# A change to a kernel

A Trainium2 kernel in raw Bass. Each change is traced through the code before it is run; then its result is given, and at the end why.

## The inputs

From the reference program:

~~~python
D_MODEL = 2048
BATCH = 1
SEQ = 256
DEPTH = 1
D_MIX = D_MODEL
ATTN_HEADS = 8
HEAD_DIM = 128
D_ATTN = ATTN_HEADS * HEAD_DIM
SGU_GROUPS = 8
SGU_GROUP_DIM = (D_MIX - D_ATTN) // SGU_GROUPS
D_SGU = SGU_GROUPS * SGU_GROUP_DIM
D_IN = 3 * D_ATTN + 2 * D_SGU
MOBA_BLOCK = 256
MOBA_TOPK = 3
Q_CHUNK = 32
SGU_CHUNK = 128
D_FF = 5632
EPS = 1e-6
NEG_INF = -1e30
kernel_name = 'hymba_moba_sgu_macaron'
_drawn_inputs = setup_inputs
def setup_inputs(seed: int = 0) -> dict:
    key = jax.random.key(seed)
    ks = jax.random.split(key, 20)
    n = lambda k, shape, s: jax.random.normal(k, shape, jnp.float32) * s
    gain = lambda k, shape: 1.0 + 0.05 * jax.random.normal(k, shape, jnp.float32)
    L = DEPTH
    return {
        'x': n(ks[0], (BATCH, SEQ, D_MODEL), 1.0),
        'ffn1_norm': gain(ks[1], (L, D_MODEL)),
        'ffn1_w_gate': n(ks[2], (L, D_MODEL, D_FF), D_MODEL ** -0.5),
        'ffn1_w_up': n(ks[3], (L, D_MODEL, D_FF), D_MODEL ** -0.5),
        'ffn1_w_down': n(ks[4], (L, D_FF, D_MODEL), D_FF ** -0.5),
        'mix_norm': gain(ks[5], (L, D_MODEL)),
        'w_in': n(ks[6], (L, D_MODEL, D_IN), D_MODEL ** -0.5),
        'q_norm': gain(ks[7], (L, HEAD_DIM)),
        'k_norm': gain(ks[8], (L, HEAD_DIM)),
        'sgu_ln_gain': gain(ks[9], (L, D_SGU)),
        'sgu_ln_bias': n(ks[10], (L, D_SGU), 0.02),
        'sgu_w_spatial': n(ks[11], (L, SGU_GROUPS, SGU_CHUNK, SGU_CHUNK), 0.5 * SGU_CHUNK ** -0.5),
        'sgu_b_spatial': 1.0 + 0.1 * jax.random.normal(ks[12], (L, SGU_GROUPS, SGU_CHUNK), jnp.float32),
        'attn_out_gain': gain(ks[13], (L, D_ATTN)),
        'sgu_out_gain': gain(ks[14], (L, D_SGU)),
        'w_out': n(ks[15], (L, D_MIX, D_MODEL), D_MIX ** -0.5),
        'ffn2_norm': gain(ks[16], (L, D_MODEL)),
        'ffn2_w_gate': n(ks[17], (L, D_MODEL, D_FF), D_MODEL ** -0.5),
        'ffn2_w_up': n(ks[18], (L, D_MODEL, D_FF), D_MODEL ** -0.5),
        'ffn2_w_down': n(ks[19], (L, D_FF, D_MODEL), D_FF ** -0.5),
    }
def setup_inputs(seed=0):
    import zlib
    import numpy as np
    out = dict(_drawn_inputs(seed))
    spreads = {}
    factors = {'sgu_ln_gain': 7.062, 'sgu_ln_bias': 34.419, 'ffn2_norm': 3.972}
    for name, (base, spread) in spreads.items():
        noise = np.random.default_rng([zlib.crc32(name.encode()), seed]).standard_normal(out[name].shape)
        drawn = base * np.exp(spread * noise) if base else spread * noise
        out[name] = __import__('jax').numpy.asarray(drawn.astype(out[name].dtype))
    for name, factor in factors.items():
        out[name] = (out[name] * factor).astype(out[name].dtype)
    return out
~~~

## The kernel

This version passes the check below. Parts that the changes do not touch are left out, as marked.

~~~python
from contextlib import ExitStack
import concourse.bass as bass
from concourse import mybir
ALU = mybir.AluOpType
ACT = mybir.ActivationFunctionType
AXX = mybir.AxisListType.X
F32 = mybir.dt.float32
F32R = mybir.dt.float32r
P = 128
NCOL = 512
TOK = 2
D = 2048
DFF = 5632
HEADS = 8
HD = 128
DATT = HEADS * HD
SGU_G = 8
KT = D // P
FT = DFF // P
CHUNKS = DFF // NCOL
XG = D // NCOL
PG = (3 * DATT + 2 * DATT) // NCOL
RAW = 4
SPL = 4
EPS = 1e-6
SCALE = float(HD) ** -0.5
NEG = -1e30
HALVES_D = [(2 * j, 2) for j in range(KT // 2)]
HALVES_F = [(11 * (j // 6) + 2 * (j % 6), 1 if j % 6 == 5 else 2) for j in range(24)]
assert sum(n for _, n in HALVES_F) == FT and D % P == 0
ND, NF = len(HALVES_D), len(HALVES_F)
GU0 = [0, 0]
DN0 = [0, 0]
GU0[0] = 0
DN0[0] = GU0[0] + CHUNKS * 2 * ND
IN0 = DN0[0] + XG * NF
OUT0 = IN0 + PG * ND
GU0[1] = OUT0 + XG * ND
DN0[1] = GU0[1] + CHUNKS * 2 * ND
assert all(h % (2 * RAW) == 0 for h in GU0 + DN0 + [IN0, OUT0])
TX0 = 0
TA = [TX0 + 2 * XG, 0]
TY1 = TA[0] + 2 * CHUNKS
TWS = TY1 + 2 * XG
TQK = TWS + 2
TP = TQK + 8
TAT = TP + HEADS
TSG = TAT + 4
TY2 = TSG + 4
TA[1] = TY2 + 2 * XG
SX0 = 0
SA = [SX0 + 2 * XG, 0]
SY1 = SA[0] + 2 * CHUNKS
SAT = SY1 + 2 * XG
SSG = SAT + 4
SY2 = SSG + 4
SA[1] = SY2 + 2 * XG
ROOTS = ["ffn1", "mix", "qk0", "qk1", "qk2", "qk3", "ln0", "attn", "ln1", "sgu", "ffn2"]
V_FFN1, V_MIX, V_FFN2, V_ATT, V_SGU, V_Q, V_K, V_BS = 0, 16, 32, 48, 56, 64, 65, 66
NVEC = 74
def build(nc, x, ffn1_norm, ffn1_w_gate, ffn1_w_up, ffn1_w_down, mix_norm, w_in, q_norm, k_norm,
# ... lines 62 to 66 left out
    x_rows = x[0].rearrange("(t p) d -> p t d", p=P)
    out_rows = out[0].rearrange("(t p) d -> p t d", p=P)
    with ExitStack() as ctx:
        def sb(name, shape, dt=F32, where=ctx):
            return where.enter_context(nc.sbuf_tensor(name, shape, dt))
        def sem(name):
            return ctx.enter_context(nc.semaphore(name))
        x_sb = sb("x_sb", [P, TOK, D])
        xt_hi = sb("xt_hi", [P, KT, TOK * P], F32R)
        xt_lo = sb("xt_lo", [P, KT, TOK * P], F32R)
        raw = sb("raw", [P, RAW, 4 * NCOL])
        w_hi = sb("w_hi", [P, SPL, 2 * NCOL], F32R)
        w_lo = sb("w_lo", [P, SPL, 2 * NCOL], F32R)
        stage = sb("stage", [P, TOK, NCOL])
        ident = sb("ident", [P, P])
        vec = sb("vec", [P, NVEC])
        stats = sb("stats", [P, TOK, XG, 6])
# ... lines 84 to 109 left out
            at2_hi = sb("at2_hi", [P, FT, TOK * P], F32R, ffn)
            at2_lo = sb("at2_lo", [P, FT, TOK * P], F32R, ffn)
        at_hi, at_lo = [at1_hi, at2_hi], [at1_lo, at2_lo]
        vec_rows = stage[0:NVEC, 0, 0:P]
        ws_raw = kt[:, 0:4, :].rearrange("p a (b s) -> p (a b) s", s=P)
        ln_rows = kt[:, :, :].rearrange("p h t -> p (h t)").rearrange("p (a c) -> p a c", a=2)
        gate_ps = ctx.enter_context(nc.psum_tensor("gate_ps", [P, TOK, NCOL], F32))
        up_ps = ctx.enter_context(nc.psum_tensor("up_ps", [P, TOK, NCOL], F32))
        y_ps = ctx.enter_context(nc.psum_tensor("y_ps", [P, TOK, NCOL], F32))
        turn_ps = ctx.enter_context(nc.psum_tensor("turn_ps", [P, 2, NCOL], F32))
# ... lines 120 to 125 left out
        y_done, x_ready = sem("y_done"), sem("x_ready")
        x_saved = sem("x_saved")
        turn_full = sem("turn_full")
        turn_high = sem("turn_high")
        turned = sem("turned")
        vec_landed, x_landed = sem("vec_landed"), [sem(f"x_landed{g}") for g in range(XG)]
        ident_ready, vec_turned, vec_ready = sem("ident_ready"), sem("vec_turned"), sem("vec_ready")
        pool_step, dve_step = sem("pool_step"), sem("dve_step")
        ms_ready, root_ready = sem("ms_ready"), sem("root_ready")
# ... lines 135 to 141 left out
        mixed_done, mixed_taken = sem("mixed_done"), sem("mixed_taken")
        gated_u = sem("gated_u")
        out_landed = [sem(f"out_landed{t}") for t in range(TOK)]
        def sum_done(eng, done, group, last_half, t):
            if t == 0:
                eng.wait_ge(done, group + 1)
            else:
                eng.wait_ge(split_used, last_half + 1)
# ... lines 150 to 153 left out
        def _(sp):
            def load(weights, col, halves, piece, j, first=False):
                k0 = halves[2 * j][0]
                n = halves[2 * j][1] + halves[2 * j + 1][1]
                if not first:
                    sp.wait_ge(lo_ready, 2 * piece - 2 * RAW + 2)
                src = weights[k0 * P:(k0 + n) * P, col].rearrange("(k p) n -> p k n", p=P)
                dst = raw[:, j % RAW, 0:n * NCOL].rearrange("p (k n) -> p k n", n=NCOL)
                sp.dma_start(dst, src).then_inc(raw_landed[j % RAW], 16)
            def gate_up(f, c, first=False):
                piece = GU0[f] // 2 + c * ND
                for j in range(ND // 2):
                    load(w_gate[f], bass.ts(c, NCOL), HALVES_D, piece + j, j, first)
                for j in range(ND // 2):
                    load(w_up[f], bass.ts(c, NCOL), HALVES_D, piece + ND // 2 + j, j)
            def groups(weights, halves, start, n, shift=0):
                with sp.Fori(0, n) as g:
                    for j in range(len(halves) // 2):
# ... lines 172 to 180 left out
            with sp.Fori(0, CHUNKS) as c:
                gate_up(1, c)
            groups(w_down[1], HALVES_F, DN0[1], XG)
        @block.tensor
        def _(pe):
            def half(n, j, k0, kn, lhs_hi, lhs_lo, dst, last_k, done, free=None):
                pe.wait_ge(lo_ready, n + 1)
                for t in range(TOK):
                    if free is not None:
                        pe.wait_ge(free[0], free[1] + t + 1)
                    for k in range(k0, k0 + kn):
                        hi = w_hi[:, j % SPL, (k - k0) * NCOL:(k - k0 + 1) * NCOL]
                        lo = w_lo[:, j % SPL, (k - k0) * NCOL:(k - k0 + 1) * NCOL]
                        a_hi = lhs_hi[:, k, t * P:(t + 1) * P]
                        a_lo = lhs_lo[:, k, t * P:(t + 1) * P]
                        pe.matmul(dst[:, t, :], a_hi, hi, start=(k == 0), stop=False)
                        pe.matmul(dst[:, t, :], a_hi, lo, start=False, stop=False)
                        mm = pe.matmul(dst[:, t, :], a_lo, hi, start=False, stop=(k == last_k))
                    if k == last_k and t == 0:
                        mm.then_inc(done, 1)
                mm.then_inc(split_used, 1)
            def turn_stage(u, ready, value):
                pe.wait_ge(ready, value)
                for b in range(2):
                    pe.wait_ge(turned, u + b - 1)
                    for kk in range(2):
                        for t in range(TOK):
                            mm = pe.transpose(turn_ps[:, b, kk * 256 + t * P:kk * 256 + (t + 1) * P],
                                              stage[:, t, (2 * b + kk) * P:(2 * b + kk + 1) * P], ident[:, :])
                    mm.then_inc(turn_full, 1)
            def gate_up(f, c, job, free=True, need=None):
                n = GU0[f] + c * 2 * ND
                for j, (k0, kn) in enumerate(HALVES_D):
                    if need and k0 in need:
                        pe.wait_ge(turned, need[k0])
                    half(n + j, j, k0, kn, xt_hi, xt_lo, gate_ps, KT - 1, gate_done,
                         (gate_taken, 2 * (CHUNKS * f + c - 1)) if free and j == 0 else None)
                    if j == 1:
                        job()
                for j, (k0, kn) in enumerate(HALVES_D):
                    half(n + ND + j, j, k0, kn, xt_hi, xt_lo, up_ps, KT - 1, up_done,
                         (gated_ready, 2 * (CHUNKS * f + c - 1)) if free and j == 0 else None)
            def turn_gated(f, c):
                turn_stage(TA[f] + 2 * c, gated_ready, 2 * (CHUNKS * f + c) + 2)
            def down(f, g, job, first=False):
                n = DN0[f] + g * NF
                for j, (k0, kn) in enumerate(HALVES_F):
                    if first and k0 + kn > FT - 4:
                        pe.wait_ge(turned, TA[f] + 2 * CHUNKS)
                    half(n + j, j, k0, kn, at_hi[f], at_lo[f], y_ps, FT - 1, y_done,
                         (x_ready, 2 * (2 * XG * f + g - 1)) if j == 0 and not first else None)
                    if j == 1:
                        job()
            def ffn(f):
                if f:
                    gate_up(f, 0, lambda: turn_stage(TY2 + 2 * (XG - 1), x_ready, 4 * XG), free=False,
                            need={0: TY2 + 2 * (XG - 1), (XG - 1) * 4: TY2 + 2 * XG})
                else:
                    gate_up(f, 0, lambda: None, free=False, need={k: TX0 + k // 2 + 2 for k in range(0, KT, 4)})
                with pe.Fori(1, CHUNKS) as c:
                    gate_up(f, c, lambda: turn_gated(f, c - 1))
                down(f, 0, lambda: turn_gated(f, CHUNKS - 1), first=True)
                with pe.Fori(1, XG) as g:
                    down(f, g, (lambda: None) if f else
                         (lambda: turn_stage(TY1 + 2 * (g - 1), x_ready, 2 * (2 * XG * f + g - 1) + 2)))
            pe.wait_ge(ident_ready, 2)
            pe.wait_ge(vec_landed, 16 * 8)
            pe.transpose(y_ps[:, 0, 0:NVEC], vec_rows, ident[0:NVEC, 0:NVEC]).then_inc(vec_turned, 1)
            for g in range(XG):
                pe.wait_ge(x_landed[g], 16)
                for b in range(2):
                    u = TX0 + 2 * g + b
                    if u >= 2:
                        pe.wait_ge(turned, u - 1)
                    for kk in range(2):
                        k = 4 * g + 2 * b + kk
                        for t in range(TOK):
                            mm = pe.transpose(turn_ps[:, b, kk * 256 + t * P:kk * 256 + (t + 1) * P],
                                              x_sb[:, t, k * P:(k + 1) * P], ident[:, :])
                    mm.then_inc(turn_full, 1)
            ffn(0)
            def turn_blocks(u, blocks):
                pe.wait_ge(turned, u - 1)
                for i, blk in enumerate(blocks):
                    mm = pe.transpose(turn_ps[:, u % 2, i * P:(i + 1) * P], blk, ident[:, :])
                mm.then_inc(turn_full, 1)
            def turn_rows(u, src, tiles):
                turn_blocks(u, [src[:, t, k * P:(k + 1) * P] for k in tiles for t in range(TOK)])
            def turn_ws():
# ... lines 270 to 337 left out
            def out_group(g, job, first=False):
                for j, (k0, kn) in enumerate(HALVES_D):
                    if first and k0 in (0, KT // 2, KT // 2 + 4):
                        pe.wait_ge(turned, {0: TAT + 4, KT // 2: TSG + 2, KT // 2 + 4: TSG + 4}[k0])
                    if first and j == 0:
                        pe.wait_ge(mixed_taken, 4)
                    half(OUT0 + g * ND + j, j, k0, kn, mt_hi, mt_lo, y_ps, KT - 1, y_done,
                         (x_ready, 2 * (XG + g - 1)) if j == 0 and not first else None)
                    job(j)
# ... lines 347 to 350 left out
            ffn(1)
        @block.scalar
        def _(act):
            def round_high(n, j, kn, uses, first=False):
                slot = (j // 2) % RAW
                if j % 2 == 0:
                    act.wait_ge(raw_landed[slot], 16 * uses + 16)
                if not first:
                    act.wait_ge(split_used, n - SPL + 1)
                act.activation(w_hi[:, j % SPL, 0:kn * NCOL],
                               raw[:, slot, (j % 2) * 2 * NCOL:((j % 2) * 2 + kn) * NCOL],
                               ACT.Copy).then_inc(hi_ready, 1)
            def split_x(u, k, row, dst, tiles=2):
                act.wait_ge(turn_full, u + 1)
                for kk in range(2):
                    ins = act.activation(dst[:, bass.ds(k + kk, 1), :] if not isinstance(k, int) else dst[:, k + kk, :],
# ... lines 367 to 372 left out
            def split_group(u0, g, row, dst):
                for b in range(2):
                    bank_of[0] = b
                    split_x(u0 + b, 4 * g + 2 * b, row, dst)
            def split_gated(f, c):
                for b in range(2):
                    act.wait_ge(turn_full, TA[f] + 2 * c + b + 1)
                    act.activation(at_hi[f][:, bass.ds(4 * c + 2 * b, 2), :],
                                   turn_ps[:, b, :].rearrange("p (k t) -> p k t", k=2),
                                   ACT.Copy).then_inc(turn_high, 1)
            def silu(f, c):
                for t in range(TOK):
                    sum_done(act, gate_done, CHUNKS * f + c, GU0[f] + 2 * ND * c + ND - 1, t)
                    act.activation(stage[:, t, :], gate_ps[:, t, :], ACT.Silu,
                                   scale=root[:, ROOTS.index(["ffn1", "ffn2"][f]), t:t + 1]).then_inc(gate_taken, 1)
            def gate_up(f, c, job, first=False):
                n = GU0[f] + c * 2 * ND
                uses = GU0[f] // (2 * RAW) + c * 2
                for j, (_, kn) in enumerate(HALVES_D):
                    round_high(n + j, j, kn, uses, first and j < SPL)
                    if j == 5:
                        job()
                for j, (_, kn) in enumerate(HALVES_D):
                    round_high(n + ND + j, j, kn, uses + 1)
                    if j == 2:
                        silu(f, c)
            def down(f, g, job):
                for j, (_, kn) in enumerate(HALVES_F):
                    round_high(DN0[f] + g * NF + j, j, kn, DN0[f] // (2 * RAW) + g * 3 + j // (2 * RAW))
                    if j == 5:
                        job()
            def ffn(f):
                if f:
                    def job():
                        split_group(TY2 + 2 * (XG - 1), XG - 1, V_FFN2, xt_hi)
                        act.wait_ge(x_saved, 2 * XG)
                        act.wait_ge(root_ready, ROOTS.index("ffn2") + 1)
                    gate_up(1, 0, job)
                else:
                    gate_up(0, 0, lambda: act.wait_ge(root_ready, 1), first=True)
                with act.Fori(1, CHUNKS) as c:
                    gate_up(f, c, lambda: split_gated(f, c - 1))
                down(f, 0, lambda: split_gated(f, CHUNKS - 1))
                with act.Fori(1, XG) as g:
                    down(f, g, (lambda: None) if f else (lambda: split_group(TY1 + 2 * (g - 1), g - 1, V_MIX, xt_hi)))
            r = 0
            for src in (ffn1_norm, mix_norm, ffn2_norm, attn_out_gain, sgu_out_gain, q_norm, k_norm):
                rows = src[0].rearrange("(k p) -> k p", p=P)
                act.dma_start(vec_rows[r:r + rows.shape[0], :], rows).then_inc(vec_landed, 16)
                r += rows.shape[0]
            act.dma_start(vec_rows[r:r + SGU_G, :], sgu_b_spatial[0]).then_inc(vec_landed, 16)
            for g in range(XG):
                act.dma_start(x_sb[:, :, g * NCOL:(g + 1) * NCOL],
                              x_rows[:, :, g * NCOL:(g + 1) * NCOL]).then_inc(x_landed[g], 16)
            act.wait_ge(vec_ready, 1)
            for g in range(XG):
                split_group(TX0 + 2 * g, g, V_FFN1, xt_hi)
            ffn(0)
            root_mix = root[:, ROOTS.index("mix"), :]
            def take(g):
                dst = [q_sb, k_sb, v_sb, k_sb, None][g // 2]
                c = (g % 2) * NCOL
                if g == 9:
                    act.wait_ge(gated_u, 2)
                for t in range(TOK):
                    sum_done(act, proj_done, g, IN0 + ND * g + ND - 1, t)
# ... lines 439 to 446 left out
            def split_mixed(u, k, row):
                bank_of[0] = u % 2
                act.wait_ge(turn_full, u + 1)
                for kk in range(2):
                    ins = act.activation(mt_hi[:, k + kk, :], turn_ps[:, u % 2, kk * 256:(kk + 1) * 256],
                                         ACT.Copy, scale=vec[:, row + kk:row + kk + 1])
                ins.then_inc(turn_high, 1)
# ... lines 454 to 464 left out
                    lambda i=i: split_mixed(TSG + i, KT // 2 + 2 * i, V_SGU + 2 * i))
            for m in range(PG * ND):
                g, j = m // ND, m % ND
                round_high(IN0 + m, j, 2, IN0 // (2 * RAW) + g)
                for job in jobs.get(m, []):
                    job()
            def out_group(g, job):
                for j in range(ND):
                    round_high(OUT0 + g * ND + j, j, 2, OUT0 // (2 * RAW) + g)
                    job(j)
            out_group(0, lambda j: [f() for f in jobs.get(PG * ND + j, [])])
            with act.Fori(1, XG) as g:
# ... lines 477 to 479 left out
        def _(dve):
            steps = [0]
            def link(ins):
                steps[0] += 1
                ins.then_inc(dve_step, 1)
                dve.wait_ge(dve_step, steps[0])
            def rest_low(n, j, kn):
                slot = (j // 2) % RAW
                dve.wait_ge(hi_ready, n + 1)
                dve.tensor_tensor(w_lo[:, j % SPL, 0:kn * NCOL],
                                  raw[:, slot, (j % 2) * 2 * NCOL:((j % 2) * 2 + kn) * NCOL],
                                  w_hi[:, j % SPL, 0:kn * NCOL].bitcast(F32), ALU.subtract).then_inc(lo_ready, 1)
            def split_group(s0, g, row):
                for b in range(2):
                    dve.wait_ge(turn_high, s0 + b + 1)
                    for kk in range(2):
                        k = 4 * g + 2 * b + kk
                        ins = dve.scalar_tensor_tensor(
                            out=xt_lo[:, bass.ds(k, 1), :], in0=turn_ps[:, b:b + 1, kk * 256:(kk + 1) * 256],
                            scalar=vec[:, bass.ds(row + k, 1)], in1=xt_hi[:, bass.ds(k, 1), :].bitcast(F32),
                            op0=ALU.mult, op1=ALU.subtract)
                    ins.then_inc(turned, 1)
            def split_gated(f, c):
                for b in range(2):
                    dve.wait_ge(turn_high, SA[f] + 2 * c + b + 1)
                    k = bass.ds(4 * c + 2 * b, 2)
                    dve.tensor_tensor(at_lo[f][:, k, :], turn_ps[:, b, :].rearrange("p (k t) -> p k t", k=2),
                                      at_hi[f][:, k, :].bitcast(F32), ALU.subtract).then_inc(turned, 1)
            def gated(f, c):
                for t in range(TOK):
                    dve.wait_ge(gate_taken, 2 * (CHUNKS * f + c) + t + 1)
                    sum_done(dve, up_done, CHUNKS * f + c, GU0[f] + 2 * ND * c + 2 * ND - 1, t)
                    dve.scalar_tensor_tensor(out=stage[:, t, :], in0=up_ps[:, t, :],
                                             scalar=root[:, ROOTS.index(["ffn1", "ffn2"][f]), t:t + 1],
                                             in1=stage[:, t, :], op0=ALU.mult, op1=ALU.mult).then_inc(gated_ready, 1)
            def add_x(y, g, scale, last_half, last=False, first_of=False):
                for t in range(TOK):
                    sum_done(dve, y_done, y, last_half, t)
                    if last and not first_of:
                        dve.wait_ge(out_landed[t], 16 * g)
                    dve.scalar_tensor_tensor(out=stage[:, t, :], in0=y_ps[:, t, :], scalar=scale,
                                             in1=x_sb[:, t, bass.ts(g, NCOL)], op0=ALU.mult, op1=ALU.add)\
                       .then_inc(x_ready, 1)
                    if not last:
                        dve.wait_ge(x_ready, 2 * y + t + 1)
                        dve.bn_stats(stats[:, t, g, :] if isinstance(g, int) else stats[:, t, bass.ds(g, 1), :],
                                     stage[:, t, :]).then_inc(dve_step, 1)
            def mean_square(name, src, n, link_first=True):
                i = ROOTS.index(name)
                for t in range(TOK):
                    link(dve.bn_aggr(agg[:, t, :], src[:, t, 0:n, :].rearrange("p a b -> p (a b)")))
                link(dve.tensor_tensor(mean_sq[:, i, 0:2], agg[:, :, 0], agg[:, :, 0], ALU.mult))
                dve.scalar_tensor_tensor(out=mean_sq[:, i, 0:2], in0=mean_sq[:, i, 0:2], scalar=EPS, in1=agg[:, :, 1],
                                         op0=ALU.add, op1=ALU.add).then_inc(ms_ready, 1)
            def gate_up(f, c, jobs):
                n = GU0[f] + c * 2 * ND
                for j, (_, kn) in enumerate(HALVES_D + HALVES_D):
                    rest_low(n + j, j, kn)
                    if j in jobs:
                        jobs[j]()
            def down(f, g, jobs):
                for j, (_, kn) in enumerate(HALVES_F):
                    rest_low(DN0[f] + g * NF + j, j, kn)
                    if j in jobs:
                        jobs[j]()
            def ffn(f):
                y0 = 2 * XG * f
                if f:
                    def end_x():
                        dve.wait_ge(x_saved, 2 * XG - 1)
                        add_x(2 * XG - 1, XG - 1, 1.0, GU0[1] - 1)
                        steps[0] += 2
                        dve.wait_ge(dve_step, steps[0])
                        mean_square("ffn2", stats, XG)
                    gate_up(1, 0, {2: end_x, 5: lambda: split_group(SY2 + 2 * (XG - 1), XG - 1, V_FFN2),
                                   6: lambda: dve.wait_ge(root_ready, ROOTS.index("ffn2") + 1)})
                else:
                    gate_up(0, 0, {6: lambda: dve.wait_ge(root_ready, 1)})
                with dve.Fori(1, CHUNKS) as c:
                    gate_up(f, c, {2: lambda: gated(f, c - 1), 5: lambda: split_gated(f, c - 1)})
                down(f, 0, {2: lambda: gated(f, CHUNKS - 1), 5: lambda: split_gated(f, CHUNKS - 1)})
                if f:
                    down(f, 1, {2: lambda: add_x(y0, 0, 0.5, DN0[f] + NF - 1, last=True, first_of=True)})
                    with dve.Fori(2, XG) as g:
                        down(f, g, {2: lambda: add_x(y0 + g - 1, g - 1, 0.5, DN0[f] + NF * g - 1, last=True)})
                    add_x(y0 + XG - 1, XG - 1, 0.5, DN0[f] + NF * XG - 1, last=True)
                else:
                    def job0():
                        add_x(0, 0, 0.5, DN0[f] + NF - 1)
                    down(f, 1, {2: job0, 5: lambda: split_group(SY1, 0, V_MIX)})
                    with dve.Fori(2, XG) as g:
                        def job(g=g):
                            dve.wait_ge(x_saved, g - 1)
                            add_x(g - 1, g - 1, 0.5, DN0[f] + NF * g - 1)
                        down(f, g, {2: job, 5: lambda: split_group(SY1 + 2 * (g - 1), g - 1, V_MIX)})
                    steps[0] += 2 * (XG - 1)
            dve.memset(neg_half[:, :], -0.5).then_inc(ident_ready, 1)
            dve.wait_ge(vec_turned, 1)
            dve.tensor_copy(vec[:, :], y_ps[:, 0, 0:NVEC]).then_inc(vec_ready, 1)
            dve.wait_ge(vec_ready, 1)
            for g in range(XG):
                dve.wait_ge(x_landed[g], 16)
                for t in range(TOK):
                    dve.bn_stats(stats[:, t, g, :], x_sb[:, t, g * NCOL:(g + 1) * NCOL]).then_inc(dve_step, 1)
                    steps[0] += 1
                split_group(SX0 + 2 * g, g, V_FFN1)
            dve.wait_ge(dve_step, steps[0])
            mean_square("ffn1", stats, XG)
            ffn(0)
            def copy_ws():
                for b in range(2):
                    dve.wait_ge(turn_full, TWS + b + 1)
                    dve.tensor_copy(wst[:, 4 * b:4 * b + 4, :],
                                    turn_ps[:, b, :].rearrange("p (g t) -> p g t", t=P)).then_inc(turned, 1)
            def end_x():
                dve.wait_ge(x_saved, XG - 1)
                add_x(XG - 1, XG - 1, 0.5, IN0 - 1)
# ... lines 597 to 665 left out
            def split_mixed(u, s, k, row):
                dve.wait_ge(turn_high, s + 1)
                for kk in range(2):
                    ins = dve.scalar_tensor_tensor(
                        out=mt_lo[:, k + kk, :], in0=turn_ps[:, u % 2, kk * 256:(kk + 1) * 256],
                        scalar=vec[:, row + kk:row + kk + 1], in1=mt_hi[:, k + kk, :].bitcast(F32),
                        op0=ALU.mult, op1=ALU.subtract)
                ins.then_inc(turned, 1)
# ... lines 674 to 704 left out
            def gate_u(i):
                for t in range(TOK):
                    dve.wait_ge(proj_taken, 2 * (8 + i) + t + 1)
                    dve.wait_ge(mixed_taken, 2 * i + t + 1)
                    v = k_sb[:, t, i * NCOL:(i + 1) * NCOL]
                    dve.tensor_tensor(v, v, stage[:, t, :], ALU.mult).then_inc(gated_u, 1)
            def sgu_square():
                dve.wait_ge(gated_u, 4)
                row_stats(k_sb)
                mean_square("sgu", stats, 2)
            jobs = {2: [end_x], 5: [lambda: split_group(SY1 + 2 * (XG - 1), XG - 1, V_MIX)], 11: [copy_ws],
                    61: [lambda: ln_square(0)], 62: [lambda: ln_scale(0, 0)], 63: [lambda: ln_scale(0, 1)],
                    64: [attn_square], 65: [lambda: scale_rows("attn", q_sb, attn_scaled)],
                    67: [lambda: ln_square(1)], 71: [lambda: ln_scale(1, 0)], 72: [lambda: ln_scale(1, 1)],
# ... lines 719 to 731 left out
                jobs.setdefault(85 + i // 2, []).append(
                    lambda i=i: split_mixed(TSG + i, SSG + i, KT // 2 + 2 * i, V_SGU + 2 * i))
            for m in range(PG * ND):
                rest_low(IN0 + m, m % ND, 2)
                for job in jobs.get(m, []):
                    job()
            def out_group(g, jobs_of):
                for j in range(ND):
                    rest_low(OUT0 + g * ND + j, j, 2)
                    for job in jobs_of.get(j, []):
                        job()
            out_group(0, {j: jobs.get(PG * ND + j, []) for j in range(ND)})
            with dve.Fori(1, XG) as g:
                def job(g=g):
                    dve.wait_ge(x_saved, XG + g - 1)
                    add_x(XG + g - 1, g - 1, 1.0, OUT0 + ND * g - 1)
                out_group(g, {2: [job], 5: [lambda: split_group(SY2 + 2 * (g - 1), g - 1, V_FFN2)]})
            steps[0] += 2 * (XG - 1)
            ffn(1)
        @block.gpsimd
        def _(pool):
            pool.memset(ident[:, :], 0.0).then_inc(pool_step, 1)
            pool.wait_ge(pool_step, 1)
            pool.affine_select(out=ident[:, :], in_=ident[:, :], compare_op=ALU.not_equal, fill=1.0, base=0,
                               pattern=[[-1, P]], channel_multiplier=1).then_inc(ident_ready, 1)
# ... lines 757 to 792 left out
            with pool.Fori(0, XG) as g:
                save_x(XG + g, g)
            roots("ffn2")
            with pool.Fori(0, XG) as g:
                for t in range(TOK):
                    pool.wait_ge(x_ready, 4 * XG + 2 * g + t + 1)
                    pool.dma_start(out_rows[:, t, bass.ts(g, NCOL)], stage[:, t, :]).then_inc(out_landed[t], 16)
            for t in range(TOK):
                pool.wait_ge(out_landed[t], 16 * XG)
_INS = ["x", "ffn1_norm", "ffn1_w_gate", "ffn1_w_up", "ffn1_w_down", "mix_norm", "w_in", "q_norm", "k_norm",
        "sgu_ln_gain", "sgu_ln_bias", "sgu_w_spatial", "sgu_b_spatial", "attn_out_gain", "sgu_out_gain", "w_out",
        "ffn2_norm", "ffn2_w_gate", "ffn2_w_up", "ffn2_w_down"]
def kernel(**inputs):
# ... lines 806 to 811 left out
    for name in _INS:
        a = np.ascontiguousarray(inputs[name])
        arrays[f"in_{name}"] = a
        args.append(nc.dram_tensor(f"in_{name}", a.shape, mb.dt.from_np(a.dtype), kind="ExternalInput").ap())
    shape = tuple(inputs["x"].shape)
    args.append(nc.dram_tensor("out_x", shape, mb.dt.float32, kind="ExternalOutput").ap())
# ... lines 818 to 821 left out
~~~

## The check

Each version is built for the chip and then run in the instruction-level simulator with its race detector on. The run must end, and the outputs must be finite and agree with the reference within bounds. A version can fail by a data race, a semaphore race, a deadlock, NaN or inf, wrong values, a read of memory that it has not written, or a refusal by the build. The simulator fills memory that was never written with NaN and refuses most reads of bytes that still belong to an earlier tile.

## Change 1, to the kernel above

~~~diff
--- before.py
+++ after.py
@@ -26,7 +26,7 @@
 SCALE = float(HD) ** -0.5
 NEG = -1e30
 HALVES_D = [(2 * j, 2) for j in range(KT // 2)]
-HALVES_F = [(11 * (j // 6) + 2 * (j % 6), 1 if j % 6 == 5 else 2) for j in range(24)]
+HALVES_F = [(11 * (j // 6) + [0, 2, 4, 6, 8, 9][j % 6], 1 if j % 6 == 4 else 2) for j in range(24)]
 assert sum(n for _, n in HALVES_F) == FT and D % P == 0
 ND, NF = len(HALVES_D), len(HALVES_F)
 GU0 = [0, 0]
@@ -110,7 +110,7 @@
             at2_hi = sb("at2_hi", [P, FT, TOK * P], F32R, ffn)
             at2_lo = sb("at2_lo", [P, FT, TOK * P], F32R, ffn)
         at_hi, at_lo = [at1_hi, at2_hi], [at1_lo, at2_lo]
-        vec_rows = stage[0:NVEC, 0, 0:P]
+        vec_rows = stage[0:NVEC, :, 0:P]
         ws_raw = kt[:, 0:4, :].rearrange("p a (b s) -> p (a b) s", s=P)
         ln_rows = kt[:, :, :].rearrange("p h t -> p (h t)").rearrange("p (a c) -> p a c", a=2)
         gate_ps = ctx.enter_context(nc.psum_tensor("gate_ps", [P, TOK, NCOL], F32))
@@ -128,7 +128,8 @@
         turn_full = sem("turn_full")
         turn_high = sem("turn_high")
         turned = sem("turned")
-        vec_landed, x_landed = sem("vec_landed"), [sem(f"x_landed{g}") for g in range(XG)]
+        vec_landed, vecs_landed = sem("vec_landed"), sem("vecs_landed")
+        x_landed = [sem(f"x_landed{g}") for g in range(XG)]
         ident_ready, vec_turned, vec_ready = sem("ident_ready"), sem("vec_turned"), sem("vec_ready")
         pool_step, dve_step = sem("pool_step"), sem("dve_step")
         ms_ready, root_ready = sem("ms_ready"), sem("root_ready")
@@ -142,6 +143,7 @@
         mixed_done, mixed_taken = sem("mixed_done"), sem("mixed_taken")
         gated_u = sem("gated_u")
         out_landed = [sem(f"out_landed{t}") for t in range(TOK)]
+        last_landed = sem("last_landed")
         def sum_done(eng, done, group, last_half, t):
             if t == 0:
                 eng.wait_ge(done, group + 1)
@@ -163,6 +165,9 @@
             def gate_up(f, c, first=False):
                 piece = GU0[f] // 2 + c * ND
                 for j in range(ND // 2):
+                    if first:
+                        sp.dma_start(x_sb[:, :, j * NCOL:(j + 1) * NCOL],
+                                     x_rows[:, :, j * NCOL:(j + 1) * NCOL]).then_inc(x_landed[j], 16)
                     load(w_gate[f], bass.ts(c, NCOL), HALVES_D, piece + j, j, first)
                 for j in range(ND // 2):
                     load(w_up[f], bass.ts(c, NCOL), HALVES_D, piece + ND // 2 + j, j)
@@ -181,6 +186,10 @@
             with sp.Fori(0, CHUNKS) as c:
                 gate_up(1, c)
             groups(w_down[1], HALVES_F, DN0[1], XG)
+            for t in range(TOK):
+                sp.wait_ge(x_ready, 4 * XG + 2 * (XG - 1) + t + 1)
+                sp.dma_start(out_rows[:, t, (XG - 1) * NCOL:XG * NCOL], stage[:, t, :]).then_inc(last_landed, 16)
+            sp.wait_ge(last_landed, 16 * TOK)
         @block.tensor
         def _(pe):
             def half(n, j, k0, kn, lhs_hi, lhs_lo, dst, last_k, done, free=None):
@@ -208,15 +217,31 @@
                             mm = pe.transpose(turn_ps[:, b, kk * 256 + t * P:kk * 256 + (t + 1) * P],
                                               stage[:, t, (2 * b + kk) * P:(2 * b + kk + 1) * P], ident[:, :])
                     mm.then_inc(turn_full, 1)
-            def gate_up(f, c, job, free=True, need=None):
+            def turn_x(g):
+                pe.wait_ge(x_landed[g], 16)
+                for b in range(2):
+                    u = TX0 + 2 * g + b
+                    if u >= 2:
+                        pe.wait_ge(turned, u - 1)
+                    for kk in range(2):
+                        k = 4 * g + 2 * b + kk
+                        for t in range(TOK):
+                            mm = pe.transpose(turn_ps[:, b, kk * 256 + t * P:kk * 256 + (t + 1) * P],
+                                              x_sb[:, t, k * P:(k + 1) * P], ident[:, :])
+                    mm.then_inc(turn_full, 1)
+            def turn_vectors():
+                pe.wait_ge(vecs_landed, 16 * 7)
+                pe.transpose(y_ps[:, 0, KT:NVEC], vec_rows[0:NVEC - KT, 1, :],
+                             ident[0:NVEC - KT, 0:NVEC - KT]).then_inc(vec_turned, 1)
+            def gate_up(f, c, jobs, free=True, need=None):
                 n = GU0[f] + c * 2 * ND
                 for j, (k0, kn) in enumerate(HALVES_D):
                     if need and k0 in need:
                         pe.wait_ge(turned, need[k0])
                     half(n + j, j, k0, kn, xt_hi, xt_lo, gate_ps, KT - 1, gate_done,
                          (gate_taken, 2 * (CHUNKS * f + c - 1)) if free and j == 0 else None)
-                    if j == 1:
-                        job()
+                    if j in jobs:
+                        jobs[j]()
                 for j, (k0, kn) in enumerate(HALVES_D):
                     half(n + ND + j, j, k0, kn, xt_hi, xt_lo, up_ps, KT - 1, up_done,
                          (gated_ready, 2 * (CHUNKS * f + c - 1)) if free and j == 0 else None)
@@ -233,31 +258,22 @@
                         job()
             def ffn(f):
                 if f:
-                    gate_up(f, 0, lambda: turn_stage(TY2 + 2 * (XG - 1), x_ready, 4 * XG), free=False,
+                    gate_up(f, 0, {1: lambda: turn_stage(TY2 + 2 * (XG - 1), x_ready, 4 * XG)}, free=False,
                             need={0: TY2 + 2 * (XG - 1), (XG - 1) * 4: TY2 + 2 * XG})
                 else:
-                    gate_up(f, 0, lambda: None, free=False, need={k: TX0 + k // 2 + 2 for k in range(0, KT, 4)})
+                    gate_up(f, 0, {1: lambda: turn_x(2), 3: lambda: turn_x(3), 4: turn_vectors}, free=False,
+                            need={k: TX0 + k // 2 + 2 for k in range(0, KT, 4)})
                 with pe.Fori(1, CHUNKS) as c:
-                    gate_up(f, c, lambda: turn_gated(f, c - 1))
+                    gate_up(f, c, {1: lambda: turn_gated(f, c - 1)})
                 down(f, 0, lambda: turn_gated(f, CHUNKS - 1), first=True)
                 with pe.Fori(1, XG) as g:
                     down(f, g, (lambda: None) if f else
                          (lambda: turn_stage(TY1 + 2 * (g - 1), x_ready, 2 * (2 * XG * f + g - 1) + 2)))
             pe.wait_ge(ident_ready, 2)
-            pe.wait_ge(vec_landed, 16 * 8)
-            pe.transpose(y_ps[:, 0, 0:NVEC], vec_rows, ident[0:NVEC, 0:NVEC]).then_inc(vec_turned, 1)
-            for g in range(XG):
-                pe.wait_ge(x_landed[g], 16)
-                for b in range(2):
-                    u = TX0 + 2 * g + b
-                    if u >= 2:
-                        pe.wait_ge(turned, u - 1)
-                    for kk in range(2):
-                        k = 4 * g + 2 * b + kk
-                        for t in range(TOK):
-                            mm = pe.transpose(turn_ps[:, b, kk * 256 + t * P:kk * 256 + (t + 1) * P],
-                                              x_sb[:, t, k * P:(k + 1) * P], ident[:, :])
-                    mm.then_inc(turn_full, 1)
+            pe.wait_ge(vec_landed, 16)
+            pe.transpose(y_ps[:, 0, 0:KT], vec_rows[0:KT, 0, :], ident[0:KT, 0:KT]).then_inc(vec_turned, 1)
+            turn_x(0)
+            turn_x(1)
             ffn(0)
             def turn_blocks(u, blocks):
                 pe.wait_ge(turned, u - 1)
@@ -351,14 +367,15 @@
             ffn(1)
         @block.scalar
         def _(act):
-            def round_high(n, j, kn, uses, first=False):
+            def round_high(n, j, halves, uses, first=False):
                 slot = (j // 2) % RAW
+                kn, at = halves[j][1], (halves[j][0] - halves[j - j % 2][0]) * NCOL
                 if j % 2 == 0:
                     act.wait_ge(raw_landed[slot], 16 * uses + 16)
                 if not first:
                     act.wait_ge(split_used, n - SPL + 1)
                 act.activation(w_hi[:, j % SPL, 0:kn * NCOL],
-                               raw[:, slot, (j % 2) * 2 * NCOL:((j % 2) * 2 + kn) * NCOL],
+                               raw[:, slot, at:at + kn * NCOL],
                                ACT.Copy).then_inc(hi_ready, 1)
             def split_x(u, k, row, dst, tiles=2):
                 act.wait_ge(turn_full, u + 1)
@@ -385,20 +402,20 @@
                     sum_done(act, gate_done, CHUNKS * f + c, GU0[f] + 2 * ND * c + ND - 1, t)
                     act.activation(stage[:, t, :], gate_ps[:, t, :], ACT.Silu,
                                    scale=root[:, ROOTS.index(["ffn1", "ffn2"][f]), t:t + 1]).then_inc(gate_taken, 1)
-            def gate_up(f, c, job, first=False):
+            def gate_up(f, c, jobs, first=False):
                 n = GU0[f] + c * 2 * ND
                 uses = GU0[f] // (2 * RAW) + c * 2
-                for j, (_, kn) in enumerate(HALVES_D):
-                    round_high(n + j, j, kn, uses, first and j < SPL)
-                    if j == 5:
-                        job()
-                for j, (_, kn) in enumerate(HALVES_D):
-                    round_high(n + ND + j, j, kn, uses + 1)
+                for j in range(ND):
+                    round_high(n + j, j, HALVES_D, uses, first and j < SPL)
+                    if j in jobs:
+                        jobs[j]()
+                for j in range(ND):
+                    round_high(n + ND + j, j, HALVES_D, uses + 1)
                     if j == 2:
                         silu(f, c)
             def down(f, g, job):
-                for j, (_, kn) in enumerate(HALVES_F):
-                    round_high(DN0[f] + g * NF + j, j, kn, DN0[f] // (2 * RAW) + g * 3 + j // (2 * RAW))
+                for j in range(NF):
+                    round_high(DN0[f] + g * NF + j, j, HALVES_F, DN0[f] // (2 * RAW) + g * 3 + j // (2 * RAW))
                     if j == 5:
                         job()
             def ffn(f):
@@ -407,26 +424,26 @@
                         split_group(TY2 + 2 * (XG - 1), XG - 1, V_FFN2, xt_hi)
                         act.wait_ge(x_saved, 2 * XG)
                         act.wait_ge(root_ready, ROOTS.index("ffn2") + 1)
-                    gate_up(1, 0, job)
+                    gate_up(1, 0, {5: job})
                 else:
-                    gate_up(0, 0, lambda: act.wait_ge(root_ready, 1), first=True)
+                    gate_up(0, 0, {1: lambda: split_group(TX0 + 2, 1, V_FFN1, xt_hi),
+                                   3: lambda: split_group(TX0 + 4, 2, V_FFN1, xt_hi),
+                                   5: lambda: split_group(TX0 + 6, 3, V_FFN1, xt_hi),
+                                   7: lambda: (act.wait_ge(root_ready, 1), act.wait_ge(vec_ready, 2))}, first=True)
                 with act.Fori(1, CHUNKS) as c:
-                    gate_up(f, c, lambda: split_gated(f, c - 1))
+                    gate_up(f, c, {5: lambda: split_gated(f, c - 1)})
                 down(f, 0, lambda: split_gated(f, CHUNKS - 1))
                 with act.Fori(1, XG) as g:
                     down(f, g, (lambda: None) if f else (lambda: split_group(TY1 + 2 * (g - 1), g - 1, V_MIX, xt_hi)))
+            act.dma_start(vec_rows[0:KT, 0, :], ffn1_norm[0].rearrange("(k p) -> k p", p=P)).then_inc(vec_landed, 16)
             r = 0
-            for src in (ffn1_norm, mix_norm, ffn2_norm, attn_out_gain, sgu_out_gain, q_norm, k_norm):
+            for src in (mix_norm, ffn2_norm, attn_out_gain, sgu_out_gain, q_norm, k_norm):
                 rows = src[0].rearrange("(k p) -> k p", p=P)
-                act.dma_start(vec_rows[r:r + rows.shape[0], :], rows).then_inc(vec_landed, 16)
+                act.dma_start(vec_rows[r:r + rows.shape[0], 1, :], rows).then_inc(vecs_landed, 16)
                 r += rows.shape[0]
-            act.dma_start(vec_rows[r:r + SGU_G, :], sgu_b_spatial[0]).then_inc(vec_landed, 16)
-            for g in range(XG):
-                act.dma_start(x_sb[:, :, g * NCOL:(g + 1) * NCOL],
-                              x_rows[:, :, g * NCOL:(g + 1) * NCOL]).then_inc(x_landed[g], 16)
+            act.dma_start(vec_rows[r:r + SGU_G, 1, :], sgu_b_spatial[0]).then_inc(vecs_landed, 16)
             act.wait_ge(vec_ready, 1)
-            for g in range(XG):
-                split_group(TX0 + 2 * g, g, V_FFN1, xt_hi)
+            split_group(TX0, 0, V_FFN1, xt_hi)
             ffn(0)
             root_mix = root[:, ROOTS.index("mix"), :]
             def take(g):
@@ -465,12 +482,12 @@
                     lambda i=i: split_mixed(TSG + i, KT // 2 + 2 * i, V_SGU + 2 * i))
             for m in range(PG * ND):
                 g, j = m // ND, m % ND
-                round_high(IN0 + m, j, 2, IN0 // (2 * RAW) + g)
+                round_high(IN0 + m, j, HALVES_D, IN0 // (2 * RAW) + g)
                 for job in jobs.get(m, []):
                     job()
             def out_group(g, job):
                 for j in range(ND):
-                    round_high(OUT0 + g * ND + j, j, 2, OUT0 // (2 * RAW) + g)
+                    round_high(OUT0 + g * ND + j, j, HALVES_D, OUT0 // (2 * RAW) + g)
                     job(j)
             out_group(0, lambda j: [f() for f in jobs.get(PG * ND + j, [])])
             with act.Fori(1, XG) as g:
@@ -483,11 +500,12 @@
                 steps[0] += 1
                 ins.then_inc(dve_step, 1)
                 dve.wait_ge(dve_step, steps[0])
-            def rest_low(n, j, kn):
+            def rest_low(n, j, halves):
                 slot = (j // 2) % RAW
+                kn, at = halves[j][1], (halves[j][0] - halves[j - j % 2][0]) * NCOL
                 dve.wait_ge(hi_ready, n + 1)
                 dve.tensor_tensor(w_lo[:, j % SPL, 0:kn * NCOL],
-                                  raw[:, slot, (j % 2) * 2 * NCOL:((j % 2) * 2 + kn) * NCOL],
+                                  raw[:, slot, at:at + kn * NCOL],
                                   w_hi[:, j % SPL, 0:kn * NCOL].bitcast(F32), ALU.subtract).then_inc(lo_ready, 1)
             def split_group(s0, g, row):
                 for b in range(2):
@@ -533,13 +551,13 @@
                                          op0=ALU.add, op1=ALU.add).then_inc(ms_ready, 1)
             def gate_up(f, c, jobs):
                 n = GU0[f] + c * 2 * ND
-                for j, (_, kn) in enumerate(HALVES_D + HALVES_D):
-                    rest_low(n + j, j, kn)
+                for j in range(2 * ND):
+                    rest_low(n + j, j % ND, HALVES_D)
                     if j in jobs:
                         jobs[j]()
             def down(f, g, jobs):
-                for j, (_, kn) in enumerate(HALVES_F):
-                    rest_low(DN0[f] + g * NF + j, j, kn)
+                for j in range(NF):
+                    rest_low(DN0[f] + g * NF + j, j, HALVES_F)
                     if j in jobs:
                         jobs[j]()
             def ffn(f):
@@ -551,40 +569,50 @@
                         steps[0] += 2
                         dve.wait_ge(dve_step, steps[0])
                         mean_square("ffn2", stats, XG)
-                    gate_up(1, 0, {2: end_x, 5: lambda: split_group(SY2 + 2 * (XG - 1), XG - 1, V_FFN2),
+                    gate_up(1, 0, {1: end_x, 5: lambda: split_group(SY2 + 2 * (XG - 1), XG - 1, V_FFN2),
                                    6: lambda: dve.wait_ge(root_ready, ROOTS.index("ffn2") + 1)})
                 else:
-                    gate_up(0, 0, {6: lambda: dve.wait_ge(root_ready, 1)})
+                    def x_stats(g):
+                        for t in range(TOK):
+                            dve.bn_stats(stats[:, t, g, :], x_sb[:, t, g * NCOL:(g + 1) * NCOL]).then_inc(dve_step, 1)
+                            steps[0] += 1
+                    def split_and_stats(g):
+                        split_group(SX0 + 2 * g, g, V_FFN1)
+                        x_stats(g - 1)
+                    def end_stats():
+                        dve.wait_ge(x_landed[XG - 1], 16)
+                        x_stats(XG - 1)
+                        dve.wait_ge(dve_step, steps[0])
+                        mean_square("ffn1", stats, XG)
+                    def take_vectors():
+                        dve.wait_ge(vec_turned, 2)
+                        dve.tensor_copy(vec[:, KT:NVEC], y_ps[:, 0, KT:NVEC]).then_inc(vec_ready, 1)
+                    gate_up(0, 0, {1: lambda: split_and_stats(1), 3: lambda: split_and_stats(2),
+                                   5: lambda: split_and_stats(3), 6: end_stats, 8: take_vectors,
+                                   9: lambda: dve.wait_ge(root_ready, 1)})
                 with dve.Fori(1, CHUNKS) as c:
                     gate_up(f, c, {2: lambda: gated(f, c - 1), 5: lambda: split_gated(f, c - 1)})
                 down(f, 0, {2: lambda: gated(f, CHUNKS - 1), 5: lambda: split_gated(f, CHUNKS - 1)})
                 if f:
-                    down(f, 1, {2: lambda: add_x(y0, 0, 0.5, DN0[f] + NF - 1, last=True, first_of=True)})
+                    down(f, 1, {1: lambda: add_x(y0, 0, 0.5, DN0[f] + NF - 1, last=True, first_of=True)})
                     with dve.Fori(2, XG) as g:
-                        down(f, g, {2: lambda: add_x(y0 + g - 1, g - 1, 0.5, DN0[f] + NF * g - 1, last=True)})
+                        down(f, g, {1: lambda: add_x(y0 + g - 1, g - 1, 0.5, DN0[f] + NF * g - 1, last=True)})
                     add_x(y0 + XG - 1, XG - 1, 0.5, DN0[f] + NF * XG - 1, last=True)
                 else:
                     def job0():
                         add_x(0, 0, 0.5, DN0[f] + NF - 1)
-                    down(f, 1, {2: job0, 5: lambda: split_group(SY1, 0, V_MIX)})
+                    down(f, 1, {1: job0, 5: lambda: split_group(SY1, 0, V_MIX)})
                     with dve.Fori(2, XG) as g:
                         def job(g=g):
                             dve.wait_ge(x_saved, g - 1)
                             add_x(g - 1, g - 1, 0.5, DN0[f] + NF * g - 1)
-                        down(f, g, {2: job, 5: lambda: split_group(SY1 + 2 * (g - 1), g - 1, V_MIX)})
+                        down(f, g, {1: job, 5: lambda: split_group(SY1 + 2 * (g - 1), g - 1, V_MIX)})
                     steps[0] += 2 * (XG - 1)
             dve.memset(neg_half[:, :], -0.5).then_inc(ident_ready, 1)
             dve.wait_ge(vec_turned, 1)
-            dve.tensor_copy(vec[:, :], y_ps[:, 0, 0:NVEC]).then_inc(vec_ready, 1)
+            dve.tensor_copy(vec[:, 0:KT], y_ps[:, 0, 0:KT]).then_inc(vec_ready, 1)
             dve.wait_ge(vec_ready, 1)
-            for g in range(XG):
-                dve.wait_ge(x_landed[g], 16)
-                for t in range(TOK):
-                    dve.bn_stats(stats[:, t, g, :], x_sb[:, t, g * NCOL:(g + 1) * NCOL]).then_inc(dve_step, 1)
-                    steps[0] += 1
-                split_group(SX0 + 2 * g, g, V_FFN1)
-            dve.wait_ge(dve_step, steps[0])
-            mean_square("ffn1", stats, XG)
+            split_group(SX0, 0, V_FFN1)
             ffn(0)
             def copy_ws():
                 for b in range(2):
@@ -712,7 +740,7 @@
                 dve.wait_ge(gated_u, 4)
                 row_stats(k_sb)
                 mean_square("sgu", stats, 2)
-            jobs = {2: [end_x], 5: [lambda: split_group(SY1 + 2 * (XG - 1), XG - 1, V_MIX)], 11: [copy_ws],
+            jobs = {1: [end_x], 5: [lambda: split_group(SY1 + 2 * (XG - 1), XG - 1, V_MIX)], 11: [copy_ws],
                     61: [lambda: ln_square(0)], 62: [lambda: ln_scale(0, 0)], 63: [lambda: ln_scale(0, 1)],
                     64: [attn_square], 65: [lambda: scale_rows("attn", q_sb, attn_scaled)],
                     67: [lambda: ln_square(1)], 71: [lambda: ln_scale(1, 0)], 72: [lambda: ln_scale(1, 1)],
@@ -732,12 +760,12 @@
                 jobs.setdefault(85 + i // 2, []).append(
                     lambda i=i: split_mixed(TSG + i, SSG + i, KT // 2 + 2 * i, V_SGU + 2 * i))
             for m in range(PG * ND):
-                rest_low(IN0 + m, m % ND, 2)
+                rest_low(IN0 + m, m % ND, HALVES_D)
                 for job in jobs.get(m, []):
                     job()
             def out_group(g, jobs_of):
                 for j in range(ND):
-                    rest_low(OUT0 + g * ND + j, j, 2)
+                    rest_low(OUT0 + g * ND + j, j, HALVES_D)
                     for job in jobs_of.get(j, []):
                         job()
             out_group(0, {j: jobs.get(PG * ND + j, []) for j in range(ND)})
@@ -745,7 +773,7 @@
                 def job(g=g):
                     dve.wait_ge(x_saved, XG + g - 1)
                     add_x(XG + g - 1, g - 1, 1.0, OUT0 + ND * g - 1)
-                out_group(g, {2: [job], 5: [lambda: split_group(SY2 + 2 * (g - 1), g - 1, V_FFN2)]})
+                out_group(g, {1: [job], 5: [lambda: split_group(SY2 + 2 * (g - 1), g - 1, V_FFN2)]})
             steps[0] += 2 * (XG - 1)
             ffn(1)
         @block.gpsimd
@@ -793,12 +821,12 @@
             with pool.Fori(0, XG) as g:
                 save_x(XG + g, g)
             roots("ffn2")
-            with pool.Fori(0, XG) as g:
+            with pool.Fori(0, XG - 1) as g:
                 for t in range(TOK):
                     pool.wait_ge(x_ready, 4 * XG + 2 * g + t + 1)
                     pool.dma_start(out_rows[:, t, bass.ts(g, NCOL)], stage[:, t, :]).then_inc(out_landed[t], 16)
             for t in range(TOK):
-                pool.wait_ge(out_landed[t], 16 * XG)
+                pool.wait_ge(out_landed[t], 16 * (XG - 1))
 _INS = ["x", "ffn1_norm", "ffn1_w_gate", "ffn1_w_up", "ffn1_w_down", "mix_norm", "w_in", "q_norm", "k_norm",
         "sgu_ln_gain", "sgu_ln_bias", "sgu_w_spatial", "sgu_b_spatial", "attn_out_gain", "sgu_out_gain", "w_out",
         "ffn2_norm", "ffn2_w_gate", "ffn2_w_up", "ffn2_w_down"]
~~~

### Trace

1. Hunks in order.
 - `HALVES_F`: the one-tile half of each six moves from index 5 to index 4.
 - `vec_rows` spans both token rows of `stage`; semaphores `vecs_landed` and `last_landed` are new.
 - SP: loads of `x` are interleaved with the first `w_gate` loads, into `x_sb`, on `x_landed`. SP also stores the last output group from `stage`.
 - PE: `turn_x(g)` replaces the opening loop. Groups 2 and 3 and `turn_vectors` (`y_ps` bank 0, columns 16 to 73) run inside `gate_up(0, 0)`.
 - ACT: `round_high` takes the halves and an offset `at` into `raw`. `gate_up` takes a dict of jobs. Splits 1 to 3 and waits on `root_ready` and `vec_ready` become jobs at 1, 3, 5 and 7. The gain loads are split into one plus seven DMAs.
 - DVE: `rest_low` gets the same offset. Splits, `x_stats`, `end_stats` and `take_vectors` become jobs at 1, 3, 5, 6 and 8. `add_x` jobs move from 2 to 1.
 - Pool: output loop shortened to three groups.

2. `HALVES_F`, first six: starts 0, 2, 4, 6, 8, 9 with sizes 2, 2, 2, 2, 1, 2. They sum to 11 and leave no gap. Pair (4, 5) has `at` = 0 and (9 − 8) * 512 = 512. Its SP load has k0 = 8, n = 3, filling 1536 of 2048 columns, and the reads end at 512 + 1024 = 1536. The last six start at 33, so the final half is k = 42, 43 and contains `last_k` = 43. In the first `down`, `k0 + kn > FT - 4` first fires at 39 + 2 = 41, before tile 40 is read. This hunk closes.

3. Gain rows. `ffn1_norm` fills 16 partitions of row 0. The other six norms and the spatial bias fill 16 + 16 + 8 + 8 + 1 + 1 + 8 = 58 partitions of row 1, and 58 = `NVEC - KT`. The seven DMAs match `16 * 7`, and waiting for the full total of one semaphore matches the Trainium skill's DMA rule that only the full count means landed. The transpose takes [58, 128] and a 58 by 58 identity to 58 output columns, 16 to 73. All operands start at partition 0, and `V_MIX` = 16 is the first row of the second batch. Legal.

4. Can `turn_vectors` write `y_ps` bank 0 while DVE still reads columns 0 to 15? The Trainium skill's PSUM page treats that as a collision per bank and quadrant. PE reaches the job at j = 4 after `need[0]`, `turned` >= 2. DVE increments `turned` in `split_group(SX0, 0, V_FFN1)`, behind `dve.wait_ge(vec_ready, 1)`, which follows completion of the first copy. The suspicion closes.

5. The opening, semaphore by semaphore. ACT waits `vec_ready` >= 1, met by the first copy. PE `turn_x(0)` gives `turn_full` 1, 2; ACT splits give `turn_high` 1, 2; DVE gives `turned` 1, 2. `turn_x(1)` waits `turned` >= 1, then 2, and yields `turn_full` 3, 4.

6. `gate_up(0, 0)`, j = 0 to 3. ACT rounds 0 and 1 without a `split_used` wait, then splits group 1 on `turn_full` 3, 4. DVE runs `rest_low` 0 and 1, then split 1, giving `turned` 3, 4. PE halves 0 and 1 need `lo_ready` 1 and 2, then `turn_x(2)` needs `turned` 3 and 4: met. ACT rounds 2, 3 and splits group 2; DVE gives `turned` 5, 6; PE does half 3 and `turn_x(3)`, reaching `turn_full` 8.

7. j = 4 to 7. ACT round 4 waits `split_used` >= 1 and round 5 waits >= 2, both met by PE halves 0 and 1. Split 3 on ACT needs `turn_full` 7, 8: met. PE half 4 has `need[8]` = 6: met; then `turn_vectors` waits `vecs_landed` >= 112, independent DMAs, and makes `vec_turned` 2. ACT rounds 6 and 7 wait `split_used` >= 3 and 4. After round 7, `hi_ready` is 8.

8. Statistics. DVE job 5 yields `turned` 8, then reads group 2 of `x_sb`; PE had waited `x_landed[2]` before the `turn_full` this chain started from. `end_stats` at 6 waits `x_landed[3]`, then `dve_step` 8, one per token and group. `mean_square("ffn1", ...)` then raises `ms_ready`. `roots` on Pool is left out; it is taken to answer with `root_ready` 1, and the next finding does not depend on it.

9. Who raises `vec_ready` to 2, and when, against the ACT wait? After round 7 the ACT first loop runs
 `7: lambda: (act.wait_ge(root_ready, 1), act.wait_ge(vec_ready, 2))`.
 Both calls are elements of a tuple, so both waits are issued. `ND` = `KT // 2` = 8, so j = 7 is the last trip, and `round_high(n + ND + j, ...)` with number 8 lies behind that wait in ACT's instruction stream. `hi_ready` thus stays at 8 until `vec_ready` is 2.

10. The DVE side: `for j in range(2 * ND)` first calls `rest_low(n + j, ...)`, then `if j in jobs: jobs[j]()`. `take_vectors` sits at key 8. At j = 7 `rest_low` needs `hi_ready` >= 8: met, with no job there. At j = 8 `rest_low(8, 0, HALVES_D)` begins with `dve.wait_ge(hi_ready, n + 1)`, which is `hi_ready` >= 9. Only after it comes `dve.tensor_copy(vec[:, KT:NVEC], ...).then_inc(vec_ready, 1)`, the second increment.

11. Could another path break the ring? The printed increments of `vec_ready` are the first copy (value 1) and `take_vectors` (value 2). `hi_ready` is raised one per rounded half, and the numbering `n + 1` admits no spare increment. `vec_turned` = 2 is already available from PE, yet DVE does not get to the wait for it. ACT stands at `vec_ready` >= 2 with the value 1; DVE stands at `hi_ready` >= 9 with the value 8. Each holds the other's increment behind its wait. No DMA timing changes that.

12. The other engines at that point: PE finishes half 7, `split_used` 8, then half 8 waits `lo_ready` >= 9, which DVE would supply. SP runs ahead until its `lo_ready` waits for `raw` slots and stops. Pool awaits later work. Nothing frees the pair.

13. Remaining places. `stage` rows are safe from `silu`, since that same `vec_ready` 2 wait stands before it. The final store on SP waits `x_ready` >= 4 * 4 + 6 + t + 1 = 23 + t, the counts for group 3, and Pool's three groups give `out_landed` 48, which `add_x` asks for as `16 * g` at g = 3. These close. `add_x` at 1 instead of 2 waits `y_done` of the previous group and `split_used` of its last half; half j = 0 of the next group waits for `x_ready`, so its two earlier rounded halves suffice without a ring.

14. Weighing: no earlier race, illegal operand or unwritten read was found in the opening. The ring of steps 9 to 11 is met in the first gate pass on every schedule. The forecast is a deadlock between ACT at `vec_ready` 2 and DVE at `hi_ready` 9.

Verdict before the run: it deadlocks (chance of passing: 3 in 100).

### Result

The version deadlocked.

~~~text
DeadlockException: Deadlock detected!
simulate(): machine quiescent with 43 timeline(s) still parked — deadlock:
  core 0 I-4787: parked on SemWait { wait: SyncWait { sync_type: semaphore, id: 125, ant_name: Some("vec_ready"), wait_mode: sem_ge_imm, wait_value: Some(2), wait_reg: None }, receive_overhead_ns: 4 }
  core 0 I-6097: parked on SemWait { wait: SyncWait { sync_type: semaphore, id: 104, ant_name: Some("hi_ready"), wait_mode: sem_ge_imm, wait_value: Some(9), wait_reg: None }, receive_overhead_ns: 7 }
  core 0 I-7854: parked on SemWait { wait: SyncWait { sync_type: semaphore, id: 105, ant_name: Some("lo_ready"), wait_mode: sem_ge_reg, wait_value: None, wait_reg: Some("SP_tmp_77") }, receive_overhead_ns: 0 }
  core 0 I-8048: parked on SemWait { wait: SyncWait { sync_type: semaphore, id: 112, ant_name: Some("x_ready"), wait_mode: sem_ge_reg, wait_value: None, wait_reg: Some("Pool_tmp_7740") }, receive_overhead_ns: 8 }
  core 0 I-945: parked on SemWait { wait: SyncWait { sync_type: semaphore, id: 105, ant_name: Some("lo_ready"), wait_mode: sem_ge_imm, wait_value: Some(9), wait_reg: None }, receive_overhead_ns: 29 }
[cut]
~~~

## Trying a fix

Steps 9 to 11 found this ring: I-4787 is the ACT wait on `vec_ready` for 2, and I-6097 the DVE wait on `hi_ready` for 9. `take_vectors` belongs at key 7, after the last `rest_low` whose rounding precedes that ACT wait.

~~~diff
--- before.py
+++ after.py
@@ -589,5 +589,5 @@
                         dve.tensor_copy(vec[:, KT:NVEC], y_ps[:, 0, KT:NVEC]).then_inc(vec_ready, 1)
                     gate_up(0, 0, {1: lambda: split_and_stats(1), 3: lambda: split_and_stats(2),
-                                   5: lambda: split_and_stats(3), 6: end_stats, 8: take_vectors,
+                                   5: lambda: split_and_stats(3), 6: end_stats, 7: take_vectors,
                                    9: lambda: dve.wait_ge(root_ready, 1)})
                 with dve.Fori(1, CHUNKS) as c:
~~~

At key 7 DVE needs only `hi_ready` 8 and `vec_turned` 2, which PE raises after half 4, so `vec_ready` reaches 2 without ACT's ninth rounding. `end_stats` still comes first, so `root_ready` can follow, and the ACT wait still guards `stage` and the later gain columns. Key 7 was free, and counts are unchanged. The remaining risk is a fault in the later groups that the early stop hid; the moved `add_x` jobs trace clean. Chance of passing: 88 in 100.

The patched version passed the check.

The pass confirms that `take_vectors` at key 7 cures the ring, and no fault showed in the later groups; the patched version was not run on a chip. It adds no excess order: ACT's wait already kept the ninth rounding behind the copy. Every part of the change stays. The `HALVES_F`, `x_sb` load, `add_x` and output-store hunks passed only together, so none is proven alone.

## Why change 1 failed

The rule comes from the code: an engine stops at its own unmet `wait_ge`, so two engines whose waits each stand ahead of the increment the other needs never move. In the kernel before the change, DVE copied all of `vec` at once ahead of its first `rest_low`, so the copy depended on no rounded half, and ACT could wait for it before `ffn(0)`.

A chip would hang too, because the code's ring depends on no timing; this was not run on one.

The trace in hindsight. The forecast before the run was right, and steps 9 to 11 decided it. Step 12's account of PE holds as well.

Step 8 rested on the left-out `roots`. The failing run settles that doubt: ACT was parked on `vec_ready`, issued after its `root_ready` wait, so `root_ready` had reached 1. The trace named no second fault, and the patched version, which differs only in the key of `take_vectors`, showed none.

To carry over. When a producer moves into a per-index job on one engine and its wait into a job on another, check whether the job runs before or after that trip's own wait. Then count whether the producer's trip needs an increment that the waiting engine issues only after its new wait.
